# A change to a kernel

A Trainium2 kernel in Tile for eight cores. Each change is traced through the code before it is run; then its result is given, and at the end why.

## The inputs

From the reference program:

~~~python
D_MODEL = 1024
BATCH = 1
SEQ = 256
DEPTH = 2
N_MIXERS = 2
N_MOBA_LAYERS = (DEPTH + 1) // 2
N_DIFF_LAYERS = DEPTH // 2
MOBA_HEAD_DIM = 64
MOBA_HEADS = D_MODEL // MOBA_HEAD_DIM
MOBA_BLOCK = 256
MOBA_TOPK = 3
MOBA_Q_CHUNK = 16
DIFF_HEAD_DIM = 64
DIFF_HEADS = D_MODEL // (2 * DIFF_HEAD_DIM)
DIFF_Q_BLOCK = 128
D_FF = 4 * D_MODEL
ROPE_THETA = 500000.0
MOBA_ROT = MOBA_HEAD_DIM // 4
DIFF_ROT = DIFF_HEAD_DIM // 4
DEEPNORM_ALPHA = (2.0 * DEPTH) ** 0.25
DEEPNORM_BETA = (8.0 * DEPTH) ** -0.25
LN_EPS = 1e-5
SUBLN_EPS = 1e-5
ADA_SCALE = 0.1
NEG_INF = -1e30
kernel_name = "moba_diffattn_deepnorm_adaln_hybrid"
_drawn_inputs = setup_float32
def setup_float32(seed: int = 0) -> dict:
    key = jax.random.key(0)
    ks = jax.random.split(key, 20)
    D = D_MODEL
    nrm = lambda k, shape: jax.random.normal(k, shape, dtype=jnp.float32)
    in_col_scale = jnp.concatenate([jnp.ones((2 * D,), jnp.float32),
                                    jnp.full((D,), DEEPNORM_BETA, jnp.float32)])
    return {
        "x": nrm(ks[0], (BATCH, SEQ, D)),
        "c": nrm(ks[1], (BATCH, D)),
        "moba_w_in": nrm(ks[2], (N_MOBA_LAYERS, D, 3 * D)) * D ** -0.5 * in_col_scale,
        "moba_w_out": nrm(ks[3], (N_MOBA_LAYERS, D, D)) * D ** -0.5 * DEEPNORM_BETA,
        "diff_w_in": nrm(ks[4], (N_DIFF_LAYERS, D, 3 * D)) * D ** -0.5 * in_col_scale,
        "diff_w_out": nrm(ks[5], (N_DIFF_LAYERS, D, D)) * D ** -0.5 * DEEPNORM_BETA,
        "diff_lam_q1": nrm(ks[6], (N_DIFF_LAYERS, DIFF_HEAD_DIM)) * 0.1,
        "diff_lam_k1": nrm(ks[7], (N_DIFF_LAYERS, DIFF_HEAD_DIM)) * 0.1,
        "diff_lam_q2": nrm(ks[8], (N_DIFF_LAYERS, DIFF_HEAD_DIM)) * 0.1,
        "diff_lam_k2": nrm(ks[9], (N_DIFF_LAYERS, DIFF_HEAD_DIM)) * 0.1,
        "diff_subln_g": 1.0 + 0.02 * nrm(ks[10], (N_DIFF_LAYERS, 2 * DIFF_HEAD_DIM)),
        "ada_w": nrm(ks[11], (DEPTH, D, 6 * D)) * D ** -0.5 * ADA_SCALE,
        "ada_b": 0.02 * nrm(ks[12], (DEPTH, 6 * D)),
        "ln_g": 1.0 + 0.02 * nrm(ks[13], (DEPTH, 2, D)),
        "ln_b": 0.02 * nrm(ks[14], (DEPTH, 2, D)),
        "mlp_w_up": nrm(ks[15], (DEPTH, D, D_FF)) * D ** -0.5,
        "mlp_w_down": nrm(ks[16], (DEPTH, D_FF, D)) * D_FF ** -0.5 * DEEPNORM_BETA,
    }
def setup_float32(seed=0):
    import zlib
    import numpy as np
    out = dict(_drawn_inputs(seed))
    spreads = {}
    factors = {'diff_lam_q1': 200.0, 'diff_lam_k1': 3.524, 'diff_lam_k2': 200.0, 'diff_subln_g': 22.343}
    for name, (base, spread) in spreads.items():
        noise = np.random.default_rng([zlib.crc32(name.encode()), seed]).standard_normal(out[name].shape)
        drawn = base * np.exp(spread * noise) if base else spread * noise
        out[name] = __import__('jax').numpy.asarray(drawn.astype(out[name].dtype))
    for name, factor in factors.items():
        out[name] = (out[name] * factor).astype(out[name].dtype)
    return out
def setup_inputs():
    return {k: jnp.asarray(v).astype(jnp.bfloat16) for k, v in setup_float32(0).items()}
~~~

## The kernel

This version passes the check below. Parts that the changes do not touch are left out, as marked.

~~~python
import math
import numpy as np
import ml_dtypes
import concourse.bass as bass
from concourse import mybir
BF = mybir.dt.bfloat16
F32 = mybir.dt.float32
AF = mybir.ActivationFunctionType
OP = mybir.AluOpType
AX = mybir.AxisListType
D, SEQ, NC = 1024, 256, 8
ALPHA = 4.0 ** 0.25
EPS = 1e-5
LAM_INIT = 0.8 - 0.6 * math.exp(-0.3)
ALL8 = ("core_a", "core_b", "hbm")
def input_shard_spec():
    return {
        "mlp_w_up": (None, None, ALL8),
        "mlp_w_down": (None, ALL8, None),
    }
def _consts():
    p = np.arange(128)
    r = p % 64
    ident = np.eye(128, dtype=np.float32)
# ... lines 25 to 43 left out
    tab = np.concatenate([c[:, :128], s[:, :128], c[:, 128:], s[:, 128:]], 1)
    small = np.concatenate([ident, rot, mask], 1).astype(ml_dtypes.bfloat16)
    return small, tab.astype(ml_dtypes.bfloat16)
def kernel(tc, ins, outs):
# ... lines 48 to 53 left out
    SYNC = mybir.DependencyInfo(mybir.DependencyClass.Sync, mybir.DependencyReason.DATA)
    V, S, PE, G = nc.vector, nc.scalar, nc.tensor, nc.gpsimd
    import contextlib
    ctx = contextlib.ExitStack()
    with ctx:
# ... lines 59 to 62 left out
        def sb(shape, dt, name, tag=None):
            return wp.tile(shape, dt, name=name, tag=tag or name)
        def ps(shape=(128, 512), dt=F32):
            return pp.tile(list(shape), dt, name="ps", tag="ps")
        warm_in = sb([128, 512], BF, "warm_in")
        V.memset(warm_in[:], 1.0)
        warm_out = pw.tile([128, 512], F32, name="warm")
        def warm(n):
            for _ in range(n):
                PE.matmul(warm_out[:], lhsT=warm_in[:, 0:128], rhs=warm_in[:], start=True, stop=True)
        pid = nc.sync.partition_id()
        pidv = nc.vector.partition_id()
        crow = sb([8, 128], BF, "crow")
        S.dma_start(out=crow[:], in_=ins["c"][0, :].rearrange("(k p) -> k p", p=128))
        small = sb([128, 512], BF, "small")
        S.dma_start(out=small[:, 0:256], in_=small_d[:, 0:256])
        S.preload_act_table_set("natural_log_exp_and_others")
        ada_w = ins["ada_w"]
        ADA = [(0, 0, 256), (0, 2048, 512), (1, 0, 256), (1, 2048, 512)]
        ada = [sb([128, 8, ADA[i][2]], BF, f"ada{i}", f"ada{i % 2}") for i in range(4)]
        def load_ada(i, pieces=1):
            l, base, n = ADA[i]
            r = []
            for j in range(pieces):
                kk = slice(j * 8 // pieces, (j + 1) * 8 // pieces)
                src = ada_w[l, :, bass.ds(pid * n + base, n)].rearrange("(k p) n -> p k n", p=128)[:, kk, :]
                r.append(nc.sync.dma_start(out=ada[i][:, kk, :], in_=src))
            return r
        wqkv = [sb([128, 8, 384], BF, f"wqkv{l}") for l in range(2)]
        def load_wqkv(l, js, ks=None):
# ... lines 93 to 101 left out
        wup = [sb([128, 8, 512], BF, f"wup{l}") for l in range(2)]
# ... lines 103 to 107 left out
        def load_wup(l, ks):
            src = ins["mlp_w_up"][l, :, :].rearrange("(k p) n -> p k n", p=128)
            return [nc.sync.dma_start(out=wup[l][:, k:k + 4, :], in_=src[:, k:k + 4, :]) for k in ks]
        def load_wdn(l, ks=(0, 2)):
            src = ins["mlp_w_down"][l, :, :].rearrange("(k p) n -> p k n", p=128)
            return [nc.sync.dma_start(out=wdn[l][:, k:k + 2, :], in_=src[:, k:k + 2, :]) for k in ks]
# ... lines 114 to 118 left out
        G.dma_start(out=brow[:], in_=ins["ada_b"].rearrange("l (t p) -> (l t) p", p=128))
        lrow = sb([65, 128], BF, "lrow")
        G.dma_start(out=lrow[0:32, :], in_=ins["ln_g"].rearrange("l i (t p) -> (l i t) p", p=128))
        G.dma_start(out=lrow[32:64, :], in_=ins["ln_b"].rearrange("l i (t p) -> (l i t) p", p=128))
        G.dma_start(out=lrow[64:65, :], in_=ins["diff_subln_g"][:, :])
# ... lines 124 to 126 left out
        tab = sb([128, 512], BF, "tab")
        ident = small[:, 0:128]
        rot = small[:, 128:256]
        mask = (small[:, 384:512], small[:, 256:512])
        modE = [sb([128, 8, n], F32, f"modE{i}") for i, n in enumerate((2, 4, 2, 4))]
        modM = [sb([128, n], F32, f"modM{i}") for i, n in enumerate((2, 4, 2, 4))]
        oE = [[sb([128, 8, 128], BF, f"oE{l}{t}") for t in range(2)] for l in range(2)]
        yE = [[sb([128, 8, 128], BF, f"yE{l}{t}") for t in range(2)] for l in range(2)]
        zE = [[sb([128, 8, 128], BF, f"zE{i}{t}") for t in range(2)] for i in range(4)]
# ... lines 136 to 144 left out
        V.memset(one1[:], 1.0)
        epsT = sb([128, 1], F32, "epsT")
        V.memset(epsT[:], EPS)
        identF = sb([128, 128], F32, "identF")
        aT = [sb([128, 8, 2], BF, f"aT{i}") for i in range(3)]
        wcT = sb([128, 5, 128], BF, "wcT")
        gbW = sb([128, 1024], BF, "gbW")
        with tc.collective(replica_groups=group, shared_outs=[t[:] for t in shared], sems=len(shared)) as cc:
            semof = dict(zip([id(t) for t in shared], cc.sems))
            def exchange(dst, src, **pat):
                s = semof[id(dst)]
                inc = cc.remote_dma_broadcast_einops(dst[:], src, remote_sem=s, **pat)
                trig = cc.last_trigger
                cc.wait_inc(s, inc, acquire=[dst[:]])
                return trig
            def gather(dst, src):
                return exchange(dst, src, repeat="R p f -> S p R f")
            def after(insts, trig):
                for i in insts:
                    tc.add_manual_dep(i.ins, trig.ins.name, SYNC, reason="load behind exchange")
            cT = sb([128, 8], BF, "cT")
            def gemv_mm(i, acc):
                for t in range(ADA[i][2] // 128):
                    for k in range(8):
                        m = PE.matmul(acc[:, t:t + 1], lhsT=ada[i][:, k, t * 128:(t + 1) * 128], rhs=cT[:, k:k + 1],
                                      start=(k == 0), stop=(k == 7))
                        first = m if t == 0 and k == 0 else first
                return first, m
            def gemv_send(i, acc, copy=V.tensor_copy):
                last = copy(modM[i][:], acc[:, 0:ADA[i][2] // 128])
                gather(modE[i], modM[i][:])
                return last
            vecT = sb([128, 161], F32, "vecT")
            lnT = vecT[:, 96:160].rearrange("p (b l i t) -> p b l i t", b=2, l=2, i=2)
            mod = [sb([128, 8 * n], F32, f"mod{i}") for i, n in enumerate((2, 4, 2, 4))]
            def finish_mod(i, e=V):
                off, n = [(0, 16), (16, 32), (48, 16), (64, 32)][i]
                e.tensor_tensor(mod[i][:], modE[i][:].rearrange("p r n -> p (r n)"), vecT[:, off:off + n], OP.add)
            def own_of(name, src, n):
                t = sb([128, n], F32, name)
                V.tensor_copy(t[:].rearrange("p (n o) -> p n o", o=1),
                              src.rearrange("p (n t) -> p n t", t=8)[:, :, bass.ds(pidv, 1)])
                return t
            def own_mod(i, bias1):
                n = (2, 4, 2, 4)[i]
                t = sb([128, n], F32, f"own{i}")
                V.tensor_tensor(t[:].rearrange("p (n o) -> p n o", o=1),
                                modE[i][:].rearrange("p r n -> p (r n)").rearrange("p (n t) -> p n t", t=8)[:, :, bass.ds(pidv, 1)],
                                bias1.rearrange("p (n o) -> p n o", o=1), OP.add)
                return t
            def fold_vec(i, l, n, scale, shift, e=V):
                s1 = sb([128, 8], F32, f"fs{i}")
                b = sb([128, 8], F32, f"fb{i}")
                e.tensor_scalar(s1[:], scale, 1.0, None, OP.add)
                e.tensor_tensor(aT[i][:, :, 0], s1[:], lnT[:, 0, l, n, :], OP.mult)
                e.tensor_tensor(b[:], s1[:], lnT[:, 1, l, n, :], OP.mult)
                e.tensor_tensor(aT[i][:, :, 1], b[:], shift, OP.add)
            def cols(i, w, j, n0, n):
                acc = ps()
                for x in range(n):
# ... lines 205 to 216 left out
            WC = [sb([128, n], BF, f"WC{i}") for i, n in enumerate((512, 384, 512))]
# ... lines 218 to 237 left out
                            PE.matmul(q.p[:, j * 129 + 128:j * 129 + 129], rhs=ones8[:, 0:1],
                                      lhsT=sE[i][t][:, x * 256 + j * 128:x * 256 + (j + 1) * 128], start=(x == 0), stop=(x == 1))
                return q
            def stats_sq(q, i, t):
                p = q.p
                q.n = 129 if i == 3 else 128
                q.MS = sb([128, 128], BF, f"MS{i}{t}")
                Rf = sb([128, 129], F32, f"R{i}{t}")
                q.Rf, q.R, q.rT = Rf, Rf[:, 0:128], Rf[:, 128:129]
                q.zz = zz[i][t]
                m2 = sb([128, 129], F32, f"m2{i}{t}", f"m2{t}")
                q.var = sb([128, 129], F32, f"var{i}{t}", f"var{t}")
                n = q.n
                S.activation(m2[:, 0:n], p[:, 0:n], AF.Square)
                S.mul(q.MS[0:64, :], p[0:64, 0:128], -1.0)
                V.tensor_tensor(q.var[:, 0:n], p[:, 129:129 + n], m2[:, 0:n], OP.subtract)
            def stats_root(q, i, t):
                n, var = q.n, q.var
                S.activation(var[:, 0:n], var[:, 0:n], AF.Ln, bias=epsT[:])
                S.activation(q.MS[64:128, :], var[64:128, 0:128], AF.Exp, scale=0.5)
                S.activation(q.Rf[:, 0:n], var[:, 0:n], AF.Exp, scale=-0.5)
                if i != 3:
                    q.mean = sb([128, 128], F32, f"mean{i}{t}")
                    q.d = sb([128, 128], F32, f"d{i}{t}")
                    S.copy(q.mean[:], q.p[:, 0:128])
            def stats_chain(q, i, t):
                stats_sq(q, i, t)
                stats_root(q, i, t)
            def r_mm(q):
                PE.matmul(q.p[:, 384:385], lhsT=q.Rf[0:1, 0:128], rhs=one1[:, 0:1], start=True, stop=True)
            def r_copy(q, t):
# ... lines 269 to 273 left out
            def residual(q, i, t, al, be, e=G):
                e.tensor_tensor(q.d[:], q.zz[:, 0, :], q.mean[:], OP.subtract)
                e.tensor_tensor(q.d[:], q.d[:], q.R, OP.mult)
                q.xa = sb([128, 128], F32, f"xa{i}{t}")
                e.tensor_scalar(q.xa[:], q.d[:], al, be, OP.mult, OP.add)
            TB = [[tab[:, t * 256 + j * 128:t * 256 + (j + 1) * 128].rearrange("p (o b) -> p o b", o=1).broadcast_to([128, 2, 128])
# ... lines 280 to 288 left out
            def v_main(l, h, at, pv_, t, last):
                at.pv = pv_[:, t * 128:(t + 1) * 128]
                for k in range(8):
                    PE.matmul(at.pv, lhsT=h(k), rhs=wqkv[l][:, k, 256:384], start=(t == 0 and k == 0),
                              stop=(last and t == 1 and k == 7))
# ... lines 294 to 299 left out
            def qk_copy(l, t, at):
                at.qk = sb([128, 256], BF, f"qk{l}{t}", f"qk{t}")
                if l == 0:
                    S.activation(at.qk[:, 0:128], at.p[:, 0:128], AF.Copy, scale=0.125)
                    S.copy(at.qk[:, 128:256], at.p[:, 128:256])
                else:
                    S.copy(at.qk[:], at.p[:, 0:256])
            def v_copy(l, t, at, q):
                at.v = sb([128, 128], BF, f"v{l}{t}")
                if q is None:
                    S.copy(at.v[:], at.pv)
                else:
                    S.activation(at.v[:], at.pv, AF.Copy, scale=q.rT)
            def rope_mm(at):
                at.pr = ps()
                PE.matmul(at.pr[:, 0:256], lhsT=rot, rhs=at.qk[:], start=True, stop=True)
            tabR = [[sb([128, 256], F32, f"tabR{t}{j}") for j in range(2)] for t in range(2)]
            def rope_tables(t, q):
                for j in range(2):
                    V.tensor_tensor(tabR[t][j][:, 128:256], tab[:, t * 256 + j * 128:t * 256 + (j + 1) * 128], q.R, OP.mult)
            def rope_dve(l, t, at):
                t1 = sb([128, 256], BF, f"rt1{l}{t}", f"rt1{t}")
                t2 = sb([128, 256], BF, f"rt2{l}{t}", f"rt2{t}")
# ... lines 323 to 331 left out
            def mask_mm(t, at):
                at.s = [ps(), ps()]
                for h in range(2):
                    PE.matmul(at.s[h][:, 0:128 * (t + 1)], lhsT=ident, rhs=mask[t], start=True, stop=False)
            def scores(t, at, ats):
                n = t + 1
                for h in range(2):
                    hp = slice(h * 64, h * 64 + 64)
                    for j in range(n):
                        PE.matmul(at.s[h][:, j * 128:(j + 1) * 128], lhsT=at.r[hp, 0:128], rhs=ats[j].r[hp, 128:256],
                                  start=False, stop=(j == n - 1))
            def rowmax(l, t, at, q):
                at.nm = [sb([128, 1], F32, f"nm{l}{t}{h}") for h in range(2)]
                for h in range(2):
                    V.tensor_reduce(at.nm[h][:], at.s[h][:, 0:128 * (t + 1)], AX.X, OP.max, negate=True)
                    if l == 1:
                        V.tensor_tensor(at.nm[h][:], at.nm[h][:], q.s8, OP.mult)
# ... lines 349 to 376 left out
            def t_copy(l, t, at):
                w = 128 * (t + 1) if l == 0 else 128
                at.pT = [sb([128, w], BF, f"pT{l}{t}{x}", f"pT{t}{x}") for x in range(len(at.t))]
                first = V.tensor_copy(at.pT[0][:], at.t[0][:, 0:w])
                if len(at.t) > 1:
                    S.copy(at.pT[1][:], at.t[1][:, 0:w])
                return first
# ... lines 384 to 404 left out
            def o_fin(l, t, at):
                oT = sb([128, 128], BF, f"oT{l}{t}")
                if l == 0:
                    V.tensor_copy(oT[:], at.o[:, 0:128])
                else:
                    V.scalar_tensor_tensor(oT[:], at.o[:, 0:128], subg[:], at.rr[:], OP.mult, OP.mult)
                gather(oE[l][t], oT[:])
# ... lines 412 to 419 left out
            def z_attn(i, t, py, g, ga, xa, xaa, loads):
                after(loads(), V.scalar_tensor_tensor(za[i][t][:], py[:, 0:128], ga, xaa, OP.mult, OP.add))
                za_send(i, t)
                V.scalar_tensor_tensor(zz[i][t][:, 0, :], py[:, 0:128], g, xa, OP.mult, OP.add)
                S.activation(zz[i][t][:, 1, :], zz[i][t][:, 0, :], AF.Square)
            def up_main(l, i, t, pu, ms, ks=range(8)):
                for m in ms:
                    for k in ks:
                        PE.matmul(pu[m // 2][:, m % 2 * 128:(m % 2 + 1) * 128], lhsT=wup[l][:, k, m * 128:(m + 1) * 128],
                                  rhs=zE[i][t][:, k, :], start=(m % 2 == 0 and k == 0), stop=False)
            def up_corr(pu, q, WC):
                for m in range(4):
                    PE.matmul(pu[m // 2][:, m % 2 * 128:(m % 2 + 1) * 128], lhsT=WC[:, m * 128:(m + 1) * 128], rhs=q.MS[:],
                              start=False, stop=(m % 2 == 1))
# ... lines 434 to 439 left out
                                           pair(pu[c])[:, :, 0:128], 0.0, R2, OP.max, OP.mult)
                    S.activation(a[:, c * 256:(c + 1) * 256], rl[:, c * 256:(c + 1) * 256], AF.Square)
                return a
            gcol = [sb([128, 8], F32, f"gcol{l}") for l in range(2)]
            def down(l, t, a, y, cs):
                for c in cs:
                    pd = ps()
                    for m in (2 * c, 2 * c + 1):
                        for k in range(4):
                            PE.matmul(pd[:, (m - 2 * c) * 128:(m - 2 * c + 1) * 128],
                                      lhsT=wdn[l][:, k, m * 128:(m + 1) * 128], rhs=a[:, k * 128:(k + 1) * 128],
                                      start=(k == 0), stop=(k == 3))
                    for m in (2 * c, 2 * c + 1):
                        src = pd[:, (m - 2 * c) * 128:(m - 2 * c + 1) * 128]
                        if c % 2 == 0:
                            last = S.activation(y[:, m, :], src, AF.Copy, scale=gcol[l][:, m:m + 1])
                        else:
                            last = V.tensor_scalar(y[:, m, :], src, gcol[l][:, m:m + 1], None, OP.mult)
                return last
            def y_send(l, t, y):
                exchange(yE[l][t], y[:], rearrange="R p S f -> S p R f")
            def y_sum(l, t, q):
                pz = ps()
                PE.matmul(pz[:, 0:128], lhsT=identF[:], rhs=q.xa[:], start=True, stop=False)
                for r in range(8):
                    PE.matmul(pz[:, 0:128], lhsT=ident, rhs=yE[l][t][:, r, :], start=False, stop=(r == 7))
                return pz
            def z_mlp(i, t, pz, a):
                V.tensor_scalar(za[i][t][:], pz[:, 0:128], a, None, OP.mult)
                za_send(i, t)
                S.copy(zz[i][t][:, 0, :], pz[:, 0:128])
                S.activation(zz[i][t][:, 1, :], pz[:, 0:128], AF.Square)
            warm(3)
            pt = ps([128, 1024], BF)
            PE.transpose(pt[:, 0:8], crow[:], ident[0:8, 0:8])
# ... lines 475 to 489 left out
            after(first, m0)
            gemv_send(0, acc0)
            G.memset(wcT[:], 0.0)
            G.tensor_copy(identF[:], ident)
            G.memset(gbW[:], 0.0)
            xT = sb([128, 8, 256], BF, "xT")
            def x_transposes(i):
# ... lines 497 to 528 left out
            lamT = sb([128, 8], F32, "lamT")
            subg = sb([128, 1], F32, "subg")
            def softmax_tail0(A, B, vmain):
# ... lines 532 to 537 left out
                v_copy(0, 0, A, None)
                v_copy(0, 1, B, None)
                diags(0, 0, A)
                transp(0, 0, A)
                rowmax(0, 1, B, None)
                t_copy(0, 0, A)
                pv(0, 0, A, [A])
                exps(0, 1, B, None)
                acc = ps()
                gemv_mm(1, acc)
                o_fin(0, 0, A)
                diags(0, 1, B)
                transp(0, 1, B)
                warm(1)
                after(load_wup(0, (4,)), gemv_send(1, acc))
                t_copy(0, 1, B)
                pv(0, 1, B, [A, B])
                o_fin(0, 1, B)
                warm(1)
            def gemv_at(i):
                acc = ps()
                gemv_mm(i, acc)
                return gemv_send(i, acc)
            A, B = Att(), Att()
# ... lines 562 to 567 left out
                    acc = ps()
                    PE.matmul(acc[:, 0:2], lhsT=one1[:], rhs=lams[:], start=True, stop=True)
            V.tensor_copy(lamT[:, 0:2], acc[:, 0:2])
            V.scalar_tensor_tensor(lamT[:, 2:3], lamT[:, 0:1], LAM_INIT, lamT[:, 1:2], OP.add, OP.subtract)
            V.tensor_scalar(lamT[:, 3:4], lamT[:, 2:3], -1.0, None, OP.mult)
            V.tensor_tensor(lamT[:, 4:5], lamT[:, 2:3], lamT[:, 3:4], OP.max)
            V.tensor_scalar(lamT[:, 4:5], lamT[:, 4:5], 1.0, None, OP.max)
            V.reciprocal(lamT[:, 5:6], lamT[:, 4:5])
            V.tensor_tensor(lamT[:, 6:7], lamT[:, 3:4], lamT[:, 5:6], OP.mult)
            V.tensor_tensor(lamT[:, 7:8], lamT[:, 5:6], lamT[:, 5:6], OP.mult)
            V.tensor_scalar(lamT[:, 7:8], lamT[:, 7:8], EPS, None, OP.mult)
            qk_copy(0, 0, A)
            rope_mm(A)
            mask_mm(0, A)
            rope_dve(0, 0, A)
            qk_copy(0, 1, B)
            rope_mm(B)
            warm(1)
            scores(0, A, [A])
            pv0 = ps()
            pt = ps([128, 1024], BF)
            PE.transpose(pt[:, 0:65], lrow[:], ident[0:65, 0:65])
            V.tensor_copy(vecT[:, 96:161], pt[:, 0:65])
            def vmain0():
                v_main(0, h0[0], A, pv0, 0, True)
                v_main(0, h0[1], B, pv0, 1, True)
            V.tensor_scalar(subg[:], vecT[:, 160:161], 1.0 - LAM_INIT, None, OP.mult)
            lnO = own_of("lnO", vecT[:, 96:160], 8)
            vecO = own_of("vecO", vecT[:, 0:96], 12)
            V.tensor_scalar(vecO[:], vecO[:], 1.0, None, OP.add)
            al = sb([128, 8], F32, "al")
            V.tensor_scalar(al[:], lnO[:], ALPHA, None, OP.mult)
            xa0 = sb([128, 256], F32, "xa0")
            G.tensor_scalar(xa0[:], xO[:].rearrange("p a b -> p (a b)"), ALPHA, None, OP.mult)
            a0 = sb([128, 1], F32, "a0")
            ga0 = sb([128, 1], F32, "ga0")
            xaa0 = sb([128, 256], F32, "xaa0")
            own = {}
            def vecs0():
                own[1] = own_mod(1, vecO[:, 2:6])
                V.tensor_tensor(a0[:], own[1][:, 2:3], lnO[:, 0:1], OP.mult)
                V.tensor_tensor(ga0[:], own[1][:, 0:1], a0[:], OP.mult)
                V.tensor_scalar(xaa0[:], xa0[:], a0[:], None, OP.mult)
                finish_mod(1, G)
                fold_vec(0, 0, 0, mod[1][:, 16:24], mod[1][:, 8:16], G)
                G.tensor_scalar(gcol[0][:], mod[1][:, 24:32], 1.0, None, OP.add)
            softmax_tail0(A, B, vmain0)
            vecs0()
            own1 = own[1]
            def wc_rows(i):
                pt = cols_rows(0, 4)
                S.copy(WC[i][:], pt[:, 0:512])
            def attn_close(l, i, g, ga, xa, xaa, loads, fill, fill2):
                z_attn(i, 0, outproj(l, 0), g, ga, xa[0], xaa[0], loads[0])
                fill()
                send_stats(i, 0)
                py = outproj(l, 1)
                z_attn(i, 1, py, g, ga, xa[1], xaa[1], loads[1])
                fill2()
            def nothing():
                return []
            T0, T1 = slice(0, 128), slice(128, 256)
            attn_close(0, 0, own1[:, 0:1], ga0[:], (xa0[:, T0], xa0[:, T1]), (xaa0[:, T0], xaa0[:, T1]), (lambda: load_wdn(0, (0,)), lambda: load_wdn(0, (2,))), lambda: cols(0, wup[0], 0, 0, 4), lambda: wc_rows(0))
            def mlp(l, i, al_, be_, gatedS, gatedA, between, nexta, mid, late, gatedZ):
                pA, pB = [ps(), ps()], [ps(), ps()]
                up_main(l, i, 0, pA, (0, 1, 2, 3), (0, 1))
                after(gatedS(), send_stats(i, 1))
# ... lines 635 to 637 left out
                stats_chain(qA, i, 0)
                up_main(l, i, 1, pB, (0, 1))
                qB = stats_mm(i, 1)
                stats_sq(qB, i, 1)
                up_corr(pA, qA, WC[i])
                aA = relu_sq(l, 0, pA, qA)
                residual(qA, i, 0, al_, be_)
                up_main(l, i, 1, pB, (2, 3))
                stats_root(qB, i, 1)
                yA = sb([128, 8, 128], BF, f"y{l}0", "y0")
                yB = sb([128, 8, 128], BF, f"y{l}1", "y1")
                down(l, 0, aA, yA, (0, 1))
                up_corr(pB, qB, WC[i])
                aB = relu_sq(l, 1, pB, qB)
                residual(qB, i, 1, al_, be_)
                after(gatedA(), down(l, 0, aA, yA, (2, 3)))
                y_send(l, 0, yA)
                between()
                down(l, 1, aB, yB, (0, 1))
                down(l, 1, aB, yB, (2, 3))
                y_send(l, 1, yB)
                a_ = nexta()
                warm(l + 1)
                z_mlp(i + 1, 0, y_sum(l, 0, qA), a_)
                mid()
                send_stats(i + 1, 0)
                z_mlp(i + 1, 1, y_sum(l, 1, qB), a_)
                late()
                warm(2 * l)
                after(gatedZ(), send_stats(i + 1, 1))
                warm(2 * l)
            def nexta0():
                own2 = own_mod(2, vecO[:, 6:8])
                a1 = sb([128, 1], F32, "a1")
                V.tensor_tensor(a1[:], own2[:, 1:2], lnO[:, 1:2], OP.mult)
                return a1[:]
            def mid0():
                finish_mod(2)
                fold_vec(1, 0, 1, mod[2][:, 8:16], mod[2][:, 0:8])
            A, B = Att(), Att()
            h1 = [lambda k, t=t: zE[1][t][:, k, :] for t in range(2)]
            def qk1(at, t):
                for j in range(2):
                    qk_main(1, h1[t], at, j, False)
            def late0():
                cols(1, wqkv[1], 0, 0, 3)
                qk1(A, 0)
            mlp(0, 0, al[:, 0:1], al[:, 4:5], lambda: load_ada(2) + load_wqkv(1, (0, 1)), lambda: load_wqkv(1, (2,)),
                lambda: gemv_at(2), nexta0, mid0, late0,
                lambda: load_ada(3, 2) + load_wout(1) + load_wup(1, (0, 4)) + load_wdn(1, (0,)))
            pv1 = warm_out
            c2 = sb([128, 2], F32, "c2")
            qA = stats_mm(1, 0)
            stats_sq(qA, 1, 0)
            stats_root(qA, 1, 0)
# ... lines 693 to 702 left out
            rope_mm(A)
            rope_dve(1, 0, A)
            stats_root(qB, 1, 1)
            residual(qA, 1, 0, al[:, 1:2], al[:, 5:6])
            residual(qB, 1, 1, al[:, 1:2], al[:, 5:6])
            r_copy(qA, 0)
            mask_mm(0, A)
            scores(0, A, [A])
            rope_tables(1, qB)
            v_main(1, h1[1], B, pv1, 1, False)
            qk_corr(B, qB, WC[1])
            qk_copy(1, 1, B)
            r_mm(qB)
            rowmax(1, 0, A, qA)
            rope_mm(B)
            rope_dve(1, 1, B)
# ... lines 719 to 727 left out
            exps(1, 1, B, qB)
            t_copy(1, 0, A)
            acc3 = ps()
            diags(1, 1, B)
            gemv_mm(3, acc3)
            transp(1, 1, B)
            v_copy(1, 0, A, qA)
            t_copy(1, 1, B)
# ... lines 736 to 742 left out
            o_root(1, B)
            o_fin(1, 0, A)
            o_fin(1, 1, B)
            warm(2)
            own3 = own_mod(3, vecO[:, 8:12])
            V.tensor_tensor(c2[:, 0:1], own3[:, 2:3], lnO[:, 2:3], OP.mult)
            V.tensor_tensor(c2[:, 1:2], own3[:, 0:1], c2[:, 0:1], OP.mult)
            xaa = []
            for t, q in ((0, qA), (1, qB)):
                xaa.append(sb([128, 128], F32, f"xaa1{t}"))
                V.tensor_scalar(xaa[t][:], q.xa[:], c2[:, 0:1], None, OP.mult)
            finish_mod(3, G)
            fold_vec(2, 1, 0, mod[3][:, 16:24], mod[3][:, 8:16], G)
            G.tensor_scalar(gcol[1][:], mod[3][:, 24:32], 1.0, None, OP.add)
            attn_close(1, 2, own3[:, 0:1], c2[:, 1:2], (qA.xa[:], qB.xa[:]), (xaa[0][:], xaa[1][:]),
                       (nothing, lambda: load_wdn(1, (2,))), lambda: None, lambda: (cols(2, wup[1], 0, 0, 4), wc_rows(2)))
            def gated_final():
                return [nc.sync.dma_start(out=gbW[0:1, :], in_=ins["ln_g"][1, 1:2, :]),
                        nc.sync.dma_start(out=gbW[64:65, :], in_=ins["ln_b"][1, 1:2, :])]
            mlp(1, 2, al[:, 2:3], al[:, 6:7], nothing, gated_final, nothing,
                lambda: lnO[:, 3:4], nothing, nothing, nothing)
            bb = [[ps(), ps()] for t in range(2)]
            def final_transposes(t):
                for c in range(2):
# ... lines 767 to 786 left out
~~~

## The check

Each version is built for the chip and then run in the instruction-level simulator with its race detector on. The run must end, and the outputs must be finite and agree with the reference within bounds. A version can fail by a data race, a semaphore race, a deadlock, NaN or inf, wrong values, a read of memory that it has not written, or a refusal by the build. The simulator fills memory that was never written with NaN and refuses most reads of bytes that still belong to an earlier tile. Tile gives a tile its slot at its first write; tiles of one tag take their slots in the order in which the code first writes them, while other ready work may be reordered; a deadlock over slots is found when the kernel is built.

## Change 1, to the kernel above

~~~diff
--- before.py
+++ after.py
@@ -78,15 +78,19 @@
         S.dma_start(out=small[:, 0:256], in_=small_d[:, 0:256])
         S.preload_act_table_set("natural_log_exp_and_others")
         ada_w = ins["ada_w"]
-        ADA = [(0, 0, 256), (0, 2048, 512), (1, 0, 256), (1, 2048, 512)]
-        ada = [sb([128, 8, ADA[i][2]], BF, f"ada{i}", f"ada{i % 2}") for i in range(4)]
+        ADA = [((0, 0, 256),), ((0, 3072, 256), (0, 2048, 128)), ((1, 0, 256), (0, 5120, 128)),
+               ((1, 3072, 256), (1, 2048, 128), (1, 5120, 128))]
+        ADN = [2, 3, 3, 4]
+        ada = [sb([128, 8, 128 * n], BF, f"ada{i}") for i, n in enumerate(ADN)]
         def load_ada(i, pieces=1):
-            l, base, n = ADA[i]
             r = []
             for j in range(pieces):
                 kk = slice(j * 8 // pieces, (j + 1) * 8 // pieces)
-                src = ada_w[l, :, bass.ds(pid * n + base, n)].rearrange("(k p) n -> p k n", p=128)[:, kk, :]
-                r.append(nc.sync.dma_start(out=ada[i][:, kk, :], in_=src))
+                o = 0
+                for l, base, n in ADA[i]:
+                    src = ada_w[l, :, bass.ds(pid * n + base, n)].rearrange("(k p) n -> p k n", p=128)[:, kk, :]
+                    r.append(nc.sync.dma_start(out=ada[i][:, kk, o:o + n], in_=src))
+                    o += n
             return r
         wqkv = [sb([128, 8, 384], BF, f"wqkv{l}") for l in range(2)]
         def load_wqkv(l, js, ks=None):
@@ -128,8 +132,8 @@
         ident = small[:, 0:128]
         rot = small[:, 128:256]
         mask = (small[:, 384:512], small[:, 256:512])
-        modE = [sb([128, 8, n], F32, f"modE{i}") for i, n in enumerate((2, 4, 2, 4))]
-        modM = [sb([128, n], F32, f"modM{i}") for i, n in enumerate((2, 4, 2, 4))]
+        modE = [sb([128, 8, 2], F32, f"modE{i}") for i in range(4)]
+        modM = [sb([128, 2], F32, f"modM{i}") for i in range(4)]
         oE = [[sb([128, 8, 128], BF, f"oE{l}{t}") for t in range(2)] for l in range(2)]
         yE = [[sb([128, 8, 128], BF, f"yE{l}{t}") for t in range(2)] for l in range(2)]
         zE = [[sb([128, 8, 128], BF, f"zE{i}{t}") for t in range(2)] for i in range(4)]
@@ -145,7 +149,6 @@
         V.memset(one1[:], 1.0)
         epsT = sb([128, 1], F32, "epsT")
         V.memset(epsT[:], EPS)
-        identF = sb([128, 128], F32, "identF")
         aT = [sb([128, 8, 2], BF, f"aT{i}") for i in range(3)]
         wcT = sb([128, 5, 128], BF, "wcT")
         gbW = sb([128, 1024], BF, "gbW")
@@ -164,34 +167,42 @@
                     tc.add_manual_dep(i.ins, trig.ins.name, SYNC, reason="load behind exchange")
             cT = sb([128, 8], BF, "cT")
             def gemv_mm(i, acc):
-                for t in range(ADA[i][2] // 128):
+                for t in range(ADN[i]):
                     for k in range(8):
                         m = PE.matmul(acc[:, t:t + 1], lhsT=ada[i][:, k, t * 128:(t + 1) * 128], rhs=cT[:, k:k + 1],
                                       start=(k == 0), stop=(k == 7))
                         first = m if t == 0 and k == 0 else first
                 return first, m
+            gate = [sb([128, 2], F32, f"gate{l}") for l in range(2)]
             def gemv_send(i, acc, copy=V.tensor_copy):
-                last = copy(modM[i][:], acc[:, 0:ADA[i][2] // 128])
+                last = copy(modM[i][:], acc[:, 0:2])
                 gather(modE[i], modM[i][:])
+                if i == 1:
+                    V.tensor_tensor(gate[0][:, 0:1], acc[:, 2:3], vecO[:, 2:3], OP.add)
+                elif i == 2:
+                    V.tensor_tensor(gate[0][:, 1:2], acc[:, 2:3], vecO[:, 5:6], OP.add)
+                elif i == 3:
+                    V.tensor_tensor(gate[1][:, 0:1], acc[:, 2:3], vecO[:, 8:9], OP.add)
+                    V.tensor_tensor(gate[1][:, 1:2], acc[:, 3:4], vecO[:, 11:12], OP.add)
                 return last
             vecT = sb([128, 161], F32, "vecT")
             lnT = vecT[:, 96:160].rearrange("p (b l i t) -> p b l i t", b=2, l=2, i=2)
-            mod = [sb([128, 8 * n], F32, f"mod{i}") for i, n in enumerate((2, 4, 2, 4))]
+            mod = [sb([128, 16], F32, f"mod{i}") for i in range(4)]
             def finish_mod(i, e=V):
-                off, n = [(0, 16), (16, 32), (48, 16), (64, 32)][i]
-                e.tensor_tensor(mod[i][:], modE[i][:].rearrange("p r n -> p (r n)"), vecT[:, off:off + n], OP.add)
+                off = (0, 24, 48, 72)[i]
+                e.tensor_tensor(mod[i][:], modE[i][:].rearrange("p r n -> p (r n)"), vecT[:, off:off + 16], OP.add)
             def own_of(name, src, n):
                 t = sb([128, n], F32, name)
                 V.tensor_copy(t[:].rearrange("p (n o) -> p n o", o=1),
                               src.rearrange("p (n t) -> p n t", t=8)[:, :, bass.ds(pidv, 1)])
                 return t
-            def own_mod(i, bias1):
-                n = (2, 4, 2, 4)[i]
-                t = sb([128, n], F32, f"own{i}")
-                V.tensor_tensor(t[:].rearrange("p (n o) -> p n o", o=1),
-                                modE[i][:].rearrange("p r n -> p (r n)").rearrange("p (n t) -> p n t", t=8)[:, :, bass.ds(pidv, 1)],
-                                bias1.rearrange("p (n o) -> p n o", o=1), OP.add)
-                return t
+            def own_a(i, g, gt):
+                t = sb([128, 3], F32, f"oa{i}")
+                m = modE[i][:].rearrange("p r n -> p (r n)")[:, 8:16]
+                V.tensor_tensor(t[:, 0:1], m[:, bass.ds(pidv, 1)], vecO[:, (1, 4, 7, 10)[i]:(1, 4, 7, 10)[i] + 1], OP.add)
+                V.tensor_tensor(t[:, 1:2], t[:, 0:1], g, OP.mult)
+                V.tensor_tensor(t[:, 2:3], t[:, 1:2], gt, OP.mult)
+                return t[:, 1:2], t[:, 2:3]
             def fold_vec(i, l, n, scale, shift, e=V):
                 s1 = sb([128, 8], F32, f"fs{i}")
                 b = sb([128, 8], F32, f"fb{i}")
@@ -238,19 +249,23 @@
                             PE.matmul(q.p[:, j * 129 + 128:j * 129 + 129], rhs=ones8[:, 0:1],
                                       lhsT=sE[i][t][:, x * 256 + j * 128:x * 256 + (j + 1) * 128], start=(x == 0), stop=(x == 1))
                 return q
-            def stats_sq(q, i, t):
+            def stats_sq(q, i, t, var=True):
                 p = q.p
                 q.n = 129 if i == 3 else 128
                 q.MS = sb([128, 128], BF, f"MS{i}{t}")
                 Rf = sb([128, 129], F32, f"R{i}{t}")
                 q.Rf, q.R, q.rT = Rf, Rf[:, 0:128], Rf[:, 128:129]
                 q.zz = zz[i][t]
-                m2 = sb([128, 129], F32, f"m2{i}{t}", f"m2{t}")
+                q.m2 = sb([128, 129], F32, f"m2{i}{t}", f"m2{t}")
                 q.var = sb([128, 129], F32, f"var{i}{t}", f"var{t}")
                 n = q.n
-                S.activation(m2[:, 0:n], p[:, 0:n], AF.Square)
+                S.activation(q.m2[:, 0:n], p[:, 0:n], AF.Square)
                 S.mul(q.MS[0:64, :], p[0:64, 0:128], -1.0)
-                V.tensor_tensor(q.var[:, 0:n], p[:, 129:129 + n], m2[:, 0:n], OP.subtract)
+                if var:
+                    stats_var(q)
+            def stats_var(q):
+                n = q.n
+                V.tensor_tensor(q.var[:, 0:n], q.p[:, 129:129 + n], q.m2[:, 0:n], OP.subtract)
             def stats_root(q, i, t):
                 n, var = q.n, q.var
                 S.activation(var[:, 0:n], var[:, 0:n], AF.Ln, bias=epsT[:])
@@ -316,7 +331,7 @@
             tabR = [[sb([128, 256], F32, f"tabR{t}{j}") for j in range(2)] for t in range(2)]
             def rope_tables(t, q):
                 for j in range(2):
-                    V.tensor_tensor(tabR[t][j][:, 128:256], tab[:, t * 256 + j * 128:t * 256 + (j + 1) * 128], q.R, OP.mult)
+                    G.tensor_tensor(tabR[t][j][:, 128:256], tab[:, t * 256 + j * 128:t * 256 + (j + 1) * 128], q.R, OP.mult)
             def rope_dve(l, t, at):
                 t1 = sb([128, 256], BF, f"rt1{l}{t}", f"rt1{t}")
                 t2 = sb([128, 256], BF, f"rt2{l}{t}", f"rt2{t}")
@@ -440,7 +455,6 @@
                                            pair(pu[c])[:, :, 0:128], 0.0, R2, OP.max, OP.mult)
                     S.activation(a[:, c * 256:(c + 1) * 256], rl[:, c * 256:(c + 1) * 256], AF.Square)
                 return a
-            gcol = [sb([128, 8], F32, f"gcol{l}") for l in range(2)]
             def down(l, t, a, y, cs):
                 for c in cs:
                     pd = ps()
@@ -449,26 +463,19 @@
                             PE.matmul(pd[:, (m - 2 * c) * 128:(m - 2 * c + 1) * 128],
                                       lhsT=wdn[l][:, k, m * 128:(m + 1) * 128], rhs=a[:, k * 128:(k + 1) * 128],
                                       start=(k == 0), stop=(k == 3))
-                    for m in (2 * c, 2 * c + 1):
-                        src = pd[:, (m - 2 * c) * 128:(m - 2 * c + 1) * 128]
-                        if c % 2 == 0:
-                            last = S.activation(y[:, m, :], src, AF.Copy, scale=gcol[l][:, m:m + 1])
-                        else:
-                            last = V.tensor_scalar(y[:, m, :], src, gcol[l][:, m:m + 1], None, OP.mult)
+                    dst = y[:, 2 * c:2 * c + 2, :].rearrange("p a b -> p (a b)")
+                    last = S.copy(dst, pd[:, 0:256]) if c % 2 == 0 else V.tensor_copy(dst, pd[:, 0:256])
                 return last
             def y_send(l, t, y):
                 exchange(yE[l][t], y[:], rearrange="R p S f -> S p R f")
-            def y_sum(l, t, q):
+            def y_sum(l, t):
                 pz = ps()
-                PE.matmul(pz[:, 0:128], lhsT=identF[:], rhs=q.xa[:], start=True, stop=False)
                 for r in range(8):
-                    PE.matmul(pz[:, 0:128], lhsT=ident, rhs=yE[l][t][:, r, :], start=False, stop=(r == 7))
+                    PE.matmul(pz[:, 0:128], lhsT=ident, rhs=yE[l][t][:, r, :], start=(r == 0), stop=(r == 7))
                 return pz
-            def z_mlp(i, t, pz, a):
-                V.tensor_scalar(za[i][t][:], pz[:, 0:128], a, None, OP.mult)
-                za_send(i, t)
-                S.copy(zz[i][t][:, 0, :], pz[:, 0:128])
-                S.activation(zz[i][t][:, 1, :], pz[:, 0:128], AF.Square)
+            def z_scaled(q, i, t, a, e=G):
+                q.xaa = sb([128, 128], F32, f"xaa{i}{t}")
+                e.tensor_scalar(q.xaa[:], q.xa[:], a, None, OP.mult)
             warm(3)
             pt = ps([128, 1024], BF)
             PE.transpose(pt[:, 0:8], crow[:], ident[0:8, 0:8])
@@ -490,7 +497,6 @@
             after(first, m0)
             gemv_send(0, acc0)
             G.memset(wcT[:], 0.0)
-            G.tensor_copy(identF[:], ident)
             G.memset(gbW[:], 0.0)
             xT = sb([128, 8, 256], BF, "xT")
             def x_transposes(i):
@@ -538,7 +544,9 @@
                 v_copy(0, 0, A, None)
                 v_copy(0, 1, B, None)
                 diags(0, 0, A)
+                warm(1)
                 transp(0, 0, A)
+                warm(2)
                 rowmax(0, 1, B, None)
                 t_copy(0, 0, A)
                 pv(0, 0, A, [A])
@@ -547,13 +555,15 @@
                 gemv_mm(1, acc)
                 o_fin(0, 0, A)
                 diags(0, 1, B)
+                warm(1)
                 transp(0, 1, B)
                 warm(1)
                 after(load_wup(0, (4,)), gemv_send(1, acc))
                 t_copy(0, 1, B)
+                lam_rest()
                 pv(0, 1, B, [A, B])
                 o_fin(0, 1, B)
-                warm(1)
+                warm(2)
             def gemv_at(i):
                 acc = ps()
                 gemv_mm(i, acc)
@@ -568,52 +578,45 @@
                     acc = ps()
                     PE.matmul(acc[:, 0:2], lhsT=one1[:], rhs=lams[:], start=True, stop=True)
             V.tensor_copy(lamT[:, 0:2], acc[:, 0:2])
-            V.scalar_tensor_tensor(lamT[:, 2:3], lamT[:, 0:1], LAM_INIT, lamT[:, 1:2], OP.add, OP.subtract)
-            V.tensor_scalar(lamT[:, 3:4], lamT[:, 2:3], -1.0, None, OP.mult)
-            V.tensor_tensor(lamT[:, 4:5], lamT[:, 2:3], lamT[:, 3:4], OP.max)
-            V.tensor_scalar(lamT[:, 4:5], lamT[:, 4:5], 1.0, None, OP.max)
-            V.reciprocal(lamT[:, 5:6], lamT[:, 4:5])
-            V.tensor_tensor(lamT[:, 6:7], lamT[:, 3:4], lamT[:, 5:6], OP.mult)
-            V.tensor_tensor(lamT[:, 7:8], lamT[:, 5:6], lamT[:, 5:6], OP.mult)
-            V.tensor_scalar(lamT[:, 7:8], lamT[:, 7:8], EPS, None, OP.mult)
+            G.tensor_tensor(lamT[:, 2:3], lamT[:, 0:1], lamT[:, 1:2], OP.subtract)
+            G.tensor_scalar(lamT[:, 2:3], lamT[:, 2:3], LAM_INIT, None, OP.add)
+            G.tensor_scalar(lamT[:, 3:4], lamT[:, 2:3], -1.0, None, OP.mult)
+            G.tensor_tensor(lamT[:, 4:5], lamT[:, 2:3], lamT[:, 3:4], OP.max)
+            G.tensor_scalar(lamT[:, 4:5], lamT[:, 4:5], 1.0, None, OP.max)
+            def lam_rest():
+                V.reciprocal(lamT[:, 5:6], lamT[:, 4:5])
+                G.tensor_tensor(lamT[:, 6:7], lamT[:, 3:4], lamT[:, 5:6], OP.mult)
+                G.tensor_tensor(lamT[:, 7:8], lamT[:, 5:6], lamT[:, 5:6], OP.mult)
+                G.tensor_scalar(lamT[:, 7:8], lamT[:, 7:8], EPS, None, OP.mult)
+                V.tensor_scalar(subg[:], vecT[:, 160:161], 1.0 - LAM_INIT, None, OP.mult)
+                V.tensor_scalar(al[:], lnO[:], ALPHA, None, OP.mult)
             qk_copy(0, 0, A)
             rope_mm(A)
             mask_mm(0, A)
             rope_dve(0, 0, A)
             qk_copy(0, 1, B)
             rope_mm(B)
+            pt = ps([128, 1024], BF)
+            PE.transpose(pt[:, 0:65], lrow[:], ident[0:65, 0:65])
             warm(1)
             scores(0, A, [A])
             pv0 = ps()
-            pt = ps([128, 1024], BF)
-            PE.transpose(pt[:, 0:65], lrow[:], ident[0:65, 0:65])
             V.tensor_copy(vecT[:, 96:161], pt[:, 0:65])
+            lnO = own_of("lnO", vecT[:, 96:160], 8)
+            vecO = own_of("vecO", vecT[:, 0:96], 12)
+            al = sb([128, 8], F32, "al")
             def vmain0():
                 v_main(0, h0[0], A, pv0, 0, True)
                 v_main(0, h0[1], B, pv0, 1, True)
-            V.tensor_scalar(subg[:], vecT[:, 160:161], 1.0 - LAM_INIT, None, OP.mult)
-            lnO = own_of("lnO", vecT[:, 96:160], 8)
-            vecO = own_of("vecO", vecT[:, 0:96], 12)
-            V.tensor_scalar(vecO[:], vecO[:], 1.0, None, OP.add)
-            al = sb([128, 8], F32, "al")
-            V.tensor_scalar(al[:], lnO[:], ALPHA, None, OP.mult)
+            G.tensor_scalar(vecO[:], vecO[:], 1.0, None, OP.add)
             xa0 = sb([128, 256], F32, "xa0")
             G.tensor_scalar(xa0[:], xO[:].rearrange("p a b -> p (a b)"), ALPHA, None, OP.mult)
-            a0 = sb([128, 1], F32, "a0")
-            ga0 = sb([128, 1], F32, "ga0")
             xaa0 = sb([128, 256], F32, "xaa0")
-            own = {}
-            def vecs0():
-                own[1] = own_mod(1, vecO[:, 2:6])
-                V.tensor_tensor(a0[:], own[1][:, 2:3], lnO[:, 0:1], OP.mult)
-                V.tensor_tensor(ga0[:], own[1][:, 0:1], a0[:], OP.mult)
-                V.tensor_scalar(xaa0[:], xa0[:], a0[:], None, OP.mult)
-                finish_mod(1, G)
-                fold_vec(0, 0, 0, mod[1][:, 16:24], mod[1][:, 8:16], G)
-                G.tensor_scalar(gcol[0][:], mod[1][:, 24:32], 1.0, None, OP.add)
             softmax_tail0(A, B, vmain0)
-            vecs0()
-            own1 = own[1]
+            a0, ga0 = own_a(1, lnO[:, 0:1], gate[0][:, 0:1])
+            V.tensor_scalar(xaa0[:], xa0[:], a0, None, OP.mult)
+            finish_mod(1, G)
+            fold_vec(0, 0, 0, mod[1][:, 8:16], mod[1][:, 0:8], G)
             def wc_rows(i):
                 pt = cols_rows(0, 4)
                 S.copy(WC[i][:], pt[:, 0:512])
@@ -627,8 +630,8 @@
             def nothing():
                 return []
             T0, T1 = slice(0, 128), slice(128, 256)
-            attn_close(0, 0, own1[:, 0:1], ga0[:], (xa0[:, T0], xa0[:, T1]), (xaa0[:, T0], xaa0[:, T1]), (lambda: load_wdn(0, (0,)), lambda: load_wdn(0, (2,))), lambda: cols(0, wup[0], 0, 0, 4), lambda: wc_rows(0))
-            def mlp(l, i, al_, be_, gatedS, gatedA, between, nexta, mid, late, gatedZ):
+            attn_close(0, 0, gate[0][:, 0:1], ga0, (xa0[:, T0], xa0[:, T1]), (xaa0[:, T0], xaa0[:, T1]), (lambda: load_wdn(0, (0,)), lambda: load_wdn(0, (2,))), lambda: (warm(3), cols(0, wup[0], 0, 0, 4)), lambda: wc_rows(0))
+            def mlp(l, i, al_, be_, gatedS, gatedA, between, vec, mid, late, gatedZ):
                 pA, pB = [ps(), ps()], [ps(), ps()]
                 up_main(l, i, 0, pA, (0, 1, 2, 3), (0, 1))
                 after(gatedS(), send_stats(i, 1))
@@ -638,9 +641,10 @@
                 stats_chain(qA, i, 0)
                 up_main(l, i, 1, pB, (0, 1))
                 qB = stats_mm(i, 1)
-                stats_sq(qB, i, 1)
+                stats_sq(qB, i, 1, False)
                 up_corr(pA, qA, WC[i])
                 aA = relu_sq(l, 0, pA, qA)
+                stats_var(qB)
                 residual(qA, i, 0, al_, be_)
                 up_main(l, i, 1, pB, (2, 3))
                 stats_root(qB, i, 1)
@@ -650,30 +654,28 @@
                 up_corr(pB, qB, WC[i])
                 aB = relu_sq(l, 1, pB, qB)
                 residual(qB, i, 1, al_, be_)
+                between()
                 after(gatedA(), down(l, 0, aA, yA, (2, 3)))
                 y_send(l, 0, yA)
-                between()
                 down(l, 1, aB, yB, (0, 1))
+                a_, ga_, g_ = vec()
+                z_scaled(qA, i, 0, a_)
                 down(l, 1, aB, yB, (2, 3))
                 y_send(l, 1, yB)
-                a_ = nexta()
+                z_scaled(qB, i, 1, a_)
                 warm(l + 1)
-                z_mlp(i + 1, 0, y_sum(l, 0, qA), a_)
+                z_attn(i + 1, 0, y_sum(l, 0), g_, ga_, qA.xa[:], qA.xaa[:], nothing)
                 mid()
                 send_stats(i + 1, 0)
-                z_mlp(i + 1, 1, y_sum(l, 1, qB), a_)
+                z_attn(i + 1, 1, y_sum(l, 1), g_, ga_, qB.xa[:], qB.xaa[:], nothing)
                 late()
                 warm(2 * l)
                 after(gatedZ(), send_stats(i + 1, 1))
                 warm(2 * l)
-            def nexta0():
-                own2 = own_mod(2, vecO[:, 6:8])
-                a1 = sb([128, 1], F32, "a1")
-                V.tensor_tensor(a1[:], own2[:, 1:2], lnO[:, 1:2], OP.mult)
-                return a1[:]
-            def mid0():
+            def vec0():
                 finish_mod(2)
-                fold_vec(1, 0, 1, mod[2][:, 8:16], mod[2][:, 0:8])
+                a, ga = own_a(2, lnO[:, 1:2], gate[0][:, 1:2])
+                return a, ga, gate[0][:, 1:2]
             A, B = Att(), Att()
             h1 = [lambda k, t=t: zE[1][t][:, k, :] for t in range(2)]
             def qk1(at, t):
@@ -683,10 +685,9 @@
                 cols(1, wqkv[1], 0, 0, 3)
                 qk1(A, 0)
             mlp(0, 0, al[:, 0:1], al[:, 4:5], lambda: load_ada(2) + load_wqkv(1, (0, 1)), lambda: load_wqkv(1, (2,)),
-                lambda: gemv_at(2), nexta0, mid0, late0,
+                lambda: gemv_at(2), vec0, lambda: fold_vec(1, 0, 1, mod[2][:, 8:16], mod[2][:, 0:8]), late0,
                 lambda: load_ada(3, 2) + load_wout(1) + load_wup(1, (0, 4)) + load_wdn(1, (0,)))
             pv1 = warm_out
-            c2 = sb([128, 2], F32, "c2")
             qA = stats_mm(1, 0)
             stats_sq(qA, 1, 0)
             stats_root(qA, 1, 0)
@@ -703,16 +704,15 @@
             rope_mm(A)
             rope_dve(1, 0, A)
             stats_root(qB, 1, 1)
+            rope_tables(1, qB)
             residual(qA, 1, 0, al[:, 1:2], al[:, 5:6])
-            residual(qB, 1, 1, al[:, 1:2], al[:, 5:6])
             r_copy(qA, 0)
             mask_mm(0, A)
-            scores(0, A, [A])
-            rope_tables(1, qB)
             v_main(1, h1[1], B, pv1, 1, False)
             qk_corr(B, qB, WC[1])
+            r_mm(qB)
             qk_copy(1, 1, B)
-            r_mm(qB)
+            scores(0, A, [A])
             rowmax(1, 0, A, qA)
             rope_mm(B)
             rope_dve(1, 1, B)
@@ -728,7 +728,9 @@
             exps(1, 1, B, qB)
             t_copy(1, 0, A)
             acc3 = ps()
+            residual(qB, 1, 1, al[:, 1:2], al[:, 5:6])
             diags(1, 1, B)
+            warm(1)
             gemv_mm(3, acc3)
             transp(1, 1, B)
             v_copy(1, 0, A, qA)
@@ -743,24 +745,22 @@
             o_root(1, B)
             o_fin(1, 0, A)
             o_fin(1, 1, B)
-            warm(2)
-            own3 = own_mod(3, vecO[:, 8:12])
-            V.tensor_tensor(c2[:, 0:1], own3[:, 2:3], lnO[:, 2:3], OP.mult)
-            V.tensor_tensor(c2[:, 1:2], own3[:, 0:1], c2[:, 0:1], OP.mult)
-            xaa = []
-            for t, q in ((0, qA), (1, qB)):
-                xaa.append(sb([128, 128], F32, f"xaa1{t}"))
-                V.tensor_scalar(xaa[t][:], q.xa[:], c2[:, 0:1], None, OP.mult)
+            warm(4)
+            c2, gc2 = own_a(3, lnO[:, 2:3], gate[1][:, 0:1])
+            z_scaled(qA, 1, 0, c2, V)
+            z_scaled(qB, 1, 1, c2, V)
             finish_mod(3, G)
-            fold_vec(2, 1, 0, mod[3][:, 16:24], mod[3][:, 8:16], G)
-            G.tensor_scalar(gcol[1][:], mod[3][:, 24:32], 1.0, None, OP.add)
-            attn_close(1, 2, own3[:, 0:1], c2[:, 1:2], (qA.xa[:], qB.xa[:]), (xaa[0][:], xaa[1][:]),
-                       (nothing, lambda: load_wdn(1, (2,))), lambda: None, lambda: (cols(2, wup[1], 0, 0, 4), wc_rows(2)))
+            fold_vec(2, 1, 0, mod[3][:, 8:16], mod[3][:, 0:8], G)
+            attn_close(1, 2, gate[1][:, 0:1], gc2, (qA.xa[:], qB.xa[:]), (qA.xaa[:], qB.xaa[:]),
+                       (nothing, lambda: load_wdn(1, (2,))), lambda: warm(2), lambda: (cols(2, wup[1], 0, 0, 4), wc_rows(2)))
             def gated_final():
                 return [nc.sync.dma_start(out=gbW[0:1, :], in_=ins["ln_g"][1, 1:2, :]),
                         nc.sync.dma_start(out=gbW[64:65, :], in_=ins["ln_b"][1, 1:2, :])]
-            mlp(1, 2, al[:, 2:3], al[:, 6:7], nothing, gated_final, nothing,
-                lambda: lnO[:, 3:4], nothing, nothing, nothing)
+            def vec1():
+                ga = sb([128, 1], F32, "ga3")
+                V.tensor_tensor(ga[:], gate[1][:, 1:2], lnO[:, 3:4], OP.mult)
+                return lnO[:, 3:4], ga[:], gate[1][:, 1:2]
+            mlp(1, 2, al[:, 2:3], al[:, 6:7], nothing, gated_final, nothing, vec1, nothing, nothing, nothing)
             bb = [[ps(), ps()] for t in range(2)]
             def final_transposes(t):
                 for c in range(2):
~~~

### Trace

1. Hunks in order.
 - ADA/ADN/`load_ada`: four own-tag `ada` tiles of 2, 3, 3 and 4 column tiles, filled by one DMA per listed segment and piece.
 - `modE`/`modM`: two columns each; `identF` is dropped.
 - `gemv_mm`/`gemv_send`: ADN[i] columns; two are gathered, the rest feed new `gate` tiles.
 - `mod`, `finish_mod`, `own_a`: new offsets and dynamic indices.
 - `stats_sq`/`stats_var` are split; `rope_tables` moves to G.
 - `gcol` is dropped; `down` copies plainly; `y_sum` loses its identity matmul; `z_mlp` becomes `z_attn` plus `z_scaled`.
 - `softmax_tail0`: extra `warm` calls and `lam_rest`; the lambda arithmetic goes to G; the `lrow` transpose moves up.
 - `mlp`: `between` and `vec` move.
 - Layer 1: `scores`, `r_mm`, `rope_tables` and `residual` move; `warm(1)` is added after `diags(1, 1, B)`; the close uses `own_a`.

2. Does the new column split cover the same modulation? Core p loads `pid * 256 + 3072` for i=1, which is tiles 24+2p and 25+2p. Over p=0, 3, 7 these are 24-25, 30-31 and 38-39: shift 24..31 and scale 32..39. `finish_mod` adds `vecT[:, 24:40]`, and the fold takes shift 0:8 and scale 8:16. For i=2 the offset is 48, and for i=3 it is 48+24=72. All agree.

3. Do the gates match? The extra column of i=1 is 2048+128p, layer 0 chunk 2 at own tile p, and `vecO[:, 2:3]` is chunk 2. For i=2, 5120 is chunk 5 with `vecO` 5. For i=3 the columns are chunks 2 and 5 of layer 1, with `vecO` 8 and 11. The `+ 1.0` on `vecO` gives one plus gate. In `own_a`, `modE[...][:, 8:16]` at `pidv` is the scale tile, with biases 4, 7 and 10 for i=1, 2 and 3. Correct.

4. Legality and writers: the gate ops read `acc[:, 2:3]` in PSUM on VectorE with an SBUF second input, hence one PSUM tensor. `gemv_send(1)` runs inside `softmax_tail0`, called after `vecO` is written and incremented on G. `gemv_send(0)` takes no gate branch. The G operands of `rope_tables`, `lam_rest` and `z_scaled` are all SBUF tiles. Each start in `gemv_mm` clears bits of the bank, but earlier columns are complete and keep their data, as the Trainium skill's PSUM page states. Closed by `start=(k == 0), stop=(k == 7)`.

5. Space: the old `ada` tags took 4096 + 8192 = 12288 B per partition; the new tiles take 12 × 2048 = 24576 B. Six `xaa` tiles add 3072 B, while the old layer-1 pair of 1024 B and the 512 B of `identF` go. The growth is small and a full total cannot be formed from the printed lines.

6. Does the MLP residual still hold? Previously y was scaled by the gate at the sender and `xa` entered through `identF`. Now `pz` is the raw sum, and `z_attn` forms `py*g + xa` with g the own gate column. The scaled copy is `py*ga + xaa`, with ga = a·gate and xaa = a·xa. For layer 1, `vec1` gives a = `lnO[:, 3:4]` and ga = gate·that. Algebra is unchanged. The names `xaa00`, `xaa01`, `xaa10`, `xaa11`, `xaa20` and `xaa21` are distinct.

7. The variance split: `stats_sq(qB, i, 1, False)` leaves `q.var` unwritten until `stats_var(qB)`, which precedes `stats_root(qB, i, 1)`. `down` with (2, 3) still returns the last instruction, the c=3 `V.tensor_copy`. `between()` now sends gather 2 before `y_send(l, 0, yA)`. `vec()` later waits for modE[2], which every core sends earlier in its own program. No cycle is formed.

8. Lambda: `(lam0 - lam1) + LAM_INIT` replaces `(lam0 + LAM_INIT) - lam1`, a rounding difference only. `lam_rest` fills columns 5..7, `subg` and `al`. The printed uses come later: `al` in `mlp` and in the two `residual` calls of layer 1, and `subg` in `o_fin` for l=1.

9. PSUM order in layer 1: `mask_mm(0, A)` first writes the two `at.s` tiles. `scores(0, A, [A])` moves later but adds no first write and still precedes `rowmax(1, 0, A, qA)`. `r_mm(qB)` writes column 384 of `q.p`, not `at.p`. First-write order in the printed part of layer 1 is unaltered.

10. Now each added `warm`. The helper writes all 512 columns: `PE.matmul(warm_out[:], lhsT=warm_in[:, 0:128], rhs=warm_in[:], start=True, stop=True)`, with `V.memset(warm_in[:], 1.0)`. Each call leaves 128.0 throughout `warm_out`. Is anything else held there? Yes: `pv1 = warm_out`. In layer 0 the V product lives in `pv0 = ps()`, so the calls added in `softmax_tail0` and `attn_close(0, ...)` touch no live data.

11. In layer 1, `v_main(1, h1[1], B, pv1, 1, False)` sets `at.pv = pv_[:, t * 128:(t + 1) * 128]`, so B's V is columns 128:256 of `warm_out`. A's call is left out. However, `start=(t == 0 and k == 0)` means B's call never starts the bank, so the t=0 call belongs in the same tile, columns 0:128.

12. The changed sequence is printed without a gap: `exps(1, 1, B, qB)`, `t_copy(1, 0, A)`, `acc3 = ps()`, `residual(...)`, `diags(1, 1, B)`, `warm(1)`, `gemv_mm(3, acc3)`, `transp(1, 1, B)`, `v_copy(1, 0, A, qA)`. The last one executes `S.activation(at.v[:], at.pv, AF.Copy, scale=q.rT)`. The first evacuation of A's V in this run thus follows the new `warm(1)`.

13. Could ordering rescue the old data? The warm matmul is a later write of the same PSUM tile as `v_main`, and `v_copy` is a later read of it. Tile records both dependencies, so the order is v_main, warm, v_copy on every schedule, with no race. With the start flag the matmul overwrites rather than adds, as the PSUM page of the Trainium skill says of the first matmul of a group. Elements 0:128 become 128.0, and A's `at.v` becomes 128·rT, the same number along each row's free dimension.

14. Could V be completed afterwards? `v_main` was called with last False, so a correction belongs to lines left out. None can stand between `warm(1)` and `v_copy(1, 0, A, qA)`, since that stretch is all printed. Even a correction added later could not bring back the erased products.

15. Consequence: layer 1's V for the first 128 keys has identical entries across the head's 128 dimensions, unrelated to x. It feeds PV, `o_fin` with `subg`, the gather and the output projection. All values stay finite: 128 times a reciprocal standard deviation. Neither unwritten memory nor stale slots are involved, since `warm_out` is one live tile. The bank is serialised by tracked dependencies.

16. The remaining calls: `warm(4)` comes after both `o_fin(1, ...)`, and `warm(2)` in the second close is later still, when V has been consumed. They do no harm.

17. Weighing: the reindexing, gates, residual algebra and slot order hold as traced. The one fault is certain on every schedule: the warm-up matmul overwrites the live V of layer 1 before its copy out. The forecast is a run that ends with finite but wrong outputs.

Verdict before the run: it gives wrong values (chance of passing: 4 in 100).

### Result

The version was refused by the build.

~~~text
AssertionError: tensor_tensor on nc.gpsimd: max with in0 dt.float32, in1 dt.float32 and out dt.float32 has no Pool-engine datapath: with a floating-point out the Pool engine runs only pow, or add, subtract and mult on floating-point inputs (neuron-cc: NCC_IBIR766 "the Pool engine only supports pow/add/subtract/mult for float TensorTensor", or NCC_IXCG966 / NCC_IXCG083 when in0 is a 32- or 64-bit integer); use nc.vector.tensor_tensor
~~~

## Trying a fix

The message refuses a float32 `max` in `tensor_tensor` on `nc.gpsimd`; floating-point Pool `tensor_tensor` has only pow, add, subtract and mult. The change moved `tensor_tensor(lamT[:, 4:5], lamT[:, 2:3], lamT[:, 3:4], OP.max)` from V to G, and `lamT` is F32. The other printed G `tensor_tensor` calls add, subtract or multiply, and the clamp is a `tensor_scalar`. The repair takes this absolute value on a capable engine, V, leaving its neighbours on G. The refusal also hides the fault of steps 10 to 15: `warm(1)` after `diags(1, 1, B)` overwrites `pv1 = warm_out` before `v_copy(1, 0, A, qA)`. That warm-up needs another bank; `acc3`, about to be started column by column in `gemv_mm`, serves.

~~~diff
--- before.py
+++ after.py
@@ -582,5 +582,5 @@
             G.tensor_scalar(lamT[:, 2:3], lamT[:, 2:3], LAM_INIT, None, OP.add)
             G.tensor_scalar(lamT[:, 3:4], lamT[:, 2:3], -1.0, None, OP.mult)
-            G.tensor_tensor(lamT[:, 4:5], lamT[:, 2:3], lamT[:, 3:4], OP.max)
+            V.tensor_tensor(lamT[:, 4:5], lamT[:, 2:3], lamT[:, 3:4], OP.max)
             G.tensor_scalar(lamT[:, 4:5], lamT[:, 4:5], 1.0, None, OP.max)
             def lam_rest():
@@ -731,5 +731,5 @@
             residual(qB, 1, 1, al[:, 1:2], al[:, 5:6])
             diags(1, 1, B)
-            warm(1)
+            PE.matmul(acc3[:], lhsT=warm_in[:, 0:128], rhs=warm_in[:], start=True, stop=True)
             gemv_mm(3, acc3)
             transp(1, 1, B)
~~~

VectorE accepts this maximum as before, and Tile orders its hand-offs with G. The warm-up matmul now leaves layer 1's V intact; `gemv_mm(3, acc3)` overwrites the four columns that `gemv_send` reads, and the first-write order of PSUM tiles is unchanged. No tile is added. Remaining risks are a refusal of the clamp's `tensor_scalar` maximum on G, the SBUF total, which grew by about 13 KiB, and slot use in left-out lines. A pass is the likelier outcome. Chance of passing: 81 in 100.

The patched version passed the check.

The run confirms that the build accepts the maximum on V and the Pool clamp, and that the patched version gives right values; it was not run on a chip. The patch cures the refusal and gives up only the move of one instruction to G. The second hunk was not tested alone, so the run does not prove the `warm_out` fault. That `gemv_send` reads `acc3` rests on left-out lines. Dropping that warm-up would also mend the place.

## Why change 1 failed

The rule that decides the case is the build's: which elementwise operations the Pool engine has depends on the instruction form and the dtypes, and a form without a datapath is refused before any value is computed. Before the change the line ran as `V.tensor_tensor`; the engine protected it. The clamp stayed on Pool as a `tensor_scalar` and was accepted.

On a chip. The build refuses this version, so no program exists and nothing reaches a chip.

The trace in hindsight. Step 4 fell short by omission; what it states is true. It took up legality, but for the Pool engine it listed "`rope_tables`, `lam_rest` and `z_scaled`" and asked only whether the tiles were in SBUF. The five `G` lines before `def lam_rest():` were not visited, and no operation was checked against its engine. Step 8 looked at that block for rounding and order, and passed over the max. The trace left unasked whether an operation legal on VectorE stays legal on Pool.

Steps 10 to 15 found a second fault in the new `warm(1)`. The printed lines support it, and the patched version moves that matmul to `acc3`, but its wrong values were never run, because the build stopped first. Step 15's "unrelated to x" is too strong: the entries would be 128 times `rT`, which that step itself calls a reciprocal standard deviation, and that depends on x. The closing claim, "The one fault is certain on every schedule", missed the refusal, which comes before any value. Step 17's forecast of "a run that ends with finite but wrong outputs" and the verdict of wrong values were therefore false as to the kind of failure, since nothing ran.

To carry over. When a change moves an elementwise instruction from VectorE to GpSimd, check its ALU operation and dtypes as well as its memory: by this message a Pool `tensor_tensor` with a float output runs only pow, or add, subtract and mult on float inputs, so a float32 max is refused.
